# A change to a kernel

A Trainium2 kernel in raw Bass. Each change is traced through the code before it is run; then its result is given, and at the end why.

## The inputs

From the reference program:

~~~python
D_MODEL = 1024
BATCH = 1
SEQ = 256
DEPTH = 2
N_MIXERS = 2
N_MLSTM = (DEPTH + 1) // 2
N_HGRN = DEPTH // 2
CHUNK = 64
M_HEADS = 8
M_DV = D_MODEL // M_HEADS
M_DQK = M_DV // 2
M_QK = M_HEADS * M_DQK
M_V = M_HEADS * M_DV
M_PROJ = 2 * M_QK + 2 * M_V + 2 * M_HEADS
CONV_K = 4
IGATE_CAP = 15.0
HG_EXPAND = 128
HG_HEADS = D_MODEL // HG_EXPAND
HG_DK = HG_EXPAND
HG_DV = D_MODEL // HG_HEADS
HG_PROJ = 2 * HG_HEADS * HG_DK + 2 * D_MODEL
D_FF = 2816
N_EXPERTS = 8
TOP_K = 2
D_FF_EXPERT = D_FF // 2
EPS = 1e-6
NEG = -1e30
F_FLOOR = 1e-30
DEPTH_2 = 1
MEM_LEN = 256
MOBA_HEADS = 8
MOBA_HEAD_DIM = 64
MOBA_BLOCK = 256
MOBA_TOPK = 3
FOX_HEADS = 8
FOX_HEAD_DIM = 64
MEM_HEADS = 4
MEM_HEAD_DIM = 128
Q_BLOCK = 128
ROPE_THETA = 500000.0
ROPE_FRACTION_DIV = 4
N_BRANCHES = 3
D_FF_2 = ((-((-8 * D_MODEL) // 3)) + 255) // 256 * 256
NORM_EPS = 1e-6
MOBA_WIDTH = MOBA_HEADS * MOBA_HEAD_DIM
FOX_WIDTH = FOX_HEADS * FOX_HEAD_DIM
MEM_WIDTH = MEM_HEADS * MEM_HEAD_DIM
def setup_inputs(seed=0):
    out = dict(first_inputs(seed))
    for name, value in second_inputs(seed + 1).items():
        if name != "x":
            out[name + "_2"] = value
    return out
def setup_inputs(seed=0):
    import zlib
    import numpy as np
    out = dict(_drawn_inputs(seed))
    spreads = {}
    factors = {'norm1_w': 3.685,
     'norm2_w': 2.859,
     'm_i_bias': 8.0,
     'm_conv_b': 8.0,
     'm_norm_w': 6.537,
     'h_norm_w': 4.588,
     'g_q_moba_2': 4.199,
     'g_k_moba_2': 5.651,
     'g_q_fox_2': 4.697,
     'g_k_fox_2': 4.615,
     'g_q_mem_2': 8.0,
     'g_k_mem_2': 8.0,
     'g_mem_2': 5.847,
     'b_forget_2': 32.272}
    for name, (base, spread) in spreads.items():
        noise = np.random.default_rng([zlib.crc32(name.encode()), seed]).standard_normal(out[name].shape)
        drawn = base * np.exp(spread * noise) if base else spread * noise
        out[name] = jnp.asarray(drawn.astype(out[name].dtype))
    for name, factor in factors.items():
        out[name] = (out[name] * factor).astype(out[name].dtype)
    return out
~~~

## The kernel

This version passes the check below. Parts that the changes do not touch are left out, as marked.

~~~python
from contextlib import ExitStack
import numpy as np
import concourse.bass as bass
from concourse import mybir
SEQ, D = 256, 1024
KT = D // 128
TT = SEQ // 128
M_HEADS, M_DQK, M_DV = 8, 64, 128
M_QK, M_V = M_HEADS * M_DQK, M_HEADS * M_DV
H_HEADS, H_D = 8, 128
D_FF, N_EXPERTS = 2816, 8
D_GROUP = D_FF // 2
# ... lines 13 to 19 left out
N_RAW_E = 6
UNIT = 2048
LEVELS = 7
# ... lines 23 to 29 stand in the diff
NORMED = ((0, 0, A_D, 0, 0), (1, A_D, A_D, 0, 1), (3, 2 * A_D, A_D, 1, 0), (4, 3 * A_D, A_D, 1, 1),
          (6, 4 * A_D, C_D, 2, 0), (None, 4 * A_D + C_D, C_D, 2, 1))
N_NORMED = len(NORMED)
PAIR_HEADS = 2 + 2 + 1 + 2 + 2 + 1 + 2 + 1
PAIR_FFN = PAIR_HEADS + 2 + 1 + 2 + 2
PAIR_LEVELS = PAIR_FFN + 16 + 2 + 2
PAIR_MOE = PAIR_LEVELS + 2 + 2 + 1 + 2 + 1 + 2
# ... lines 37 to 63 left out
FEATURE_TPS = (2, 4, 6, 8, 10, 12, 20, 22)
QK_TPS = FEATURE_TPS[-2] - 7
FEATURE_PAIRS = (2, PAIR_HEADS + 1, PAIR_FFN - 1, PAIR_LEVELS - 1,
# ... lines 67 to 96 left out
def shape_constants():
    c = np.zeros((128, C_COLS), np.float32)
    c[:, C_ID:C_ID + 128] = np.eye(128)
    row, col = np.arange(128)[:, None], np.arange(128)[None, :]
# ... lines 101 to 103 left out
    half = rot // 2
# ... lines 105 to 115 left out
    c[:, C_RANK:C_RANK + 8] = 8 - np.arange(8)
    for lev in range(LEVELS):
# ... lines 118 to 124 stand in the diff
    ALU, ACT, AX = mybir.AluOpType, mybir.ActivationFunctionType, mybir.AxisListType
    ctx = ExitStack()
    with ctx:
        ctx.enter_context(nc.allow_non_contiguous_dma(reason="small parameters"))
        def sb(name, shape, dt=fp):
            return ctx.enter_context(nc.sbuf_tensor(name, shape, dt))
        def sem(name):
            return ctx.enter_context(nc.semaphore(name))
# ... lines 133 to 135 left out
        X = sb("X", [128, TT, D])
        AHL = sb("AHL", [128, KT, 2, SEQ], fr)
        AH, AL = AHL[:, :, 0, :], AHL[:, :, 1, :]
        HH = sb("HH", [128, 12, SEQ], fr)
        HL = sb("HL", [128, 12, SEQ], fr)
        acc = sb("acc", [128, 3, UNIT])
        GB = sb("GB", [128, 2, D])
        cst = sb("cst", [128, C_COLS])
# ... lines 144 to 149 stand in the diff
        cond = sb("cond", [128, KT])
        wsm = sb("wsm", [128, KT, 88])
        gains = sb("gains", [128, 4 * A_D + 2 * C_D])
        col = sb("col", [128, 304])
        crowded = sb("crowded", [128, 1], i32)
        with ExitStack() as plain:
            AF = plain.enter_context(nc.sbuf_tensor("AF", [128, KT, SEQ], fp))
            TS = plain.enter_context(nc.sbuf_tensor("TS", [128, TT, D], fp))
            Z = plain.enter_context(nc.sbuf_tensor("Z", [128, 10240], fp))
        t_high = sb("t_high", [128, TT, D], fr)
        t_low = sb("t_low", [128, TT, D], fr)
# ... lines 161 to 163 left out
        ps = ctx.enter_context(nc.psum_tensor("ps", [128, 8, 512], fp))
# ... lines 165 to 172 left out
        lgt = col[:, 136:152].rearrange("p (i e) -> p i e", i=TT)
        oh = col[:, 152:184].rearrange("p (w i e) -> p w i e", w=2, i=TT)
        lg2 = col[:, 184:200].rearrange("p (i e) -> p i e", i=TT)
        io8 = col[:, 200:208]
        mm2 = col[:, 208:224].rearrange("p (w i) -> p w i", w=8)
        scl = col[:, 224:232]
        slot_of = col[:, 272:292].rearrange("p (i e) -> p i e", i=TT)
        slot_cur = col[:, 292:296].rearrange("p (i x) -> p i x", i=TT)
        gate_cur = col[:, 296:300].rearrange("p (i x) -> p i x", i=TT)
        crowd_f = col[:, 300:301]
# ... lines 183 to 191 left out
        ps_free = sem("ps_free")
# ... lines 193 to 203 left out
        ts_ready, tp_done, a_ready = sem("ts_ready"), sem("tp_done"), sem("a_ready")
        small_mm = sem("small_mm")
# ... lines 206 to 210 left out
        h_act, h_vec, f_set, u_free = sem("h_act"), sem("h_vec"), sem("f_set"), sem("u_free")
        l_kq, l_mm, l_free = sem("l_kq"), sem("l_mm"), [sem("l_free0"), sem("l_free1")]
# ... lines 213 to 218 stand in the diff
        tokens_set, crowd_set = sem("tokens_set"), sem("crowd_set")
        pick_set, place_tp, place_set = sem("pick_set"), sem("place_tp"), sem("place_set")
        e_gather, e_high, e_in = sem("e_gather"), sem("e_high"), sem("e_in")
# ... lines 222 to 227 stand in the diff
                                                        sem("t_tp"), sem("t_pt"), sem("t_o"), sem("t_y"))
        g_tanh = sem("g_tanh")
# ... lines 230 to 233 left out
        qk = Z[:, 0:2048].rearrange("p (k t) -> p k t", k=KT)
# ... lines 235 to 246 left out
        def h_decay(j, c):
# ... lines 248 to 250 left out
            base = 2048 - (4096 >> j)
            return hb[:, base + c * n:base + (c + 1) * n]
        Y = tok(Z[:, 0:2048])
        sil = Z[:, 2048:3072].rearrange("p (b n) -> p b n", b=2)
        hid = Z[:, 3072:4096].rearrange("p (b n) -> p b n", b=2)
        fwb = GB[:, 0, :]
        late_sums = Z[:, 0:2048]
        e_hid = acc[:, 1, :].rearrange("p (b j n) -> p b j n", b=2, j=TT)
# ... lines 259 to 265 stand in the diff
        FIRST_BANK = 6
        raw_ffn = raw_at[0:N_RAW] + [Z[:, 4096 + UNIT * i:4096 + UNIT * (i + 1)] for i in range(3)]
        qkv = Z[:, 0:7168].rearrange("p (j i n) -> p j i n", j=7, i=TT)
        mkv = Z[:, 7168:9216].rearrange("p (j i n) -> p j i n", j=2, i=TT)
        prb = Z[:, 9216:10240].rearrange("p (b n) -> p b n", b=2)
# ... lines 271 to 290 left out
        class Walk:
# ... lines 292 to 313 left out
            def next_pair(self):
                p, b = self.pair, self.pb
                self.pair, self.pb = p + 1, (b + 1) % 4
                return p, 2 * b
# ... lines 318 to 330 left out
        LEAD = 2
# ... lines 332 to 336 left out
        def _(sp):
# ... lines 338 to 384 left out
            def half(w, names, e, side=lambda j: None):
# ... lines 386 to 458 left out
            sp.dma_start(out_rows[:, :, 0:512], X[:, :, 0:512]).then_inc(out_done, 16)
            for i in range(TT):
                sp.wait_ge(out_ready, i + 2)
                sp.dma_start(out_rows[:, i, 512:D], X[:, i, 512:D]).then_inc(out_done, 16)
            sp.wait_ge(out_done, 48)
        @block.gpsimd
        def _(pool):
            pool.memset(ones[:, :], 1.0).then_inc(ones_set, 1)
            pool.wait_ge(columns_in, 16)
            pool.tensor_copy(wsm[:, :, 32:40], wsm[:, :, 8:16]).then_inc(columns_set, 1)
# ... lines 469 to 471 left out
            pool.memset(Y, 0.0).then_inc(sum_clear, 1)
        @block.scalar
        def _(act):
            steps = [0]
            def link(ins):
                steps[0] += 1
                ins.then_inc(act_step, 1)
                act.wait_ge(act_step, steps[0])
            act.dma_start(cst[:, C_ID:C_ID + 128], t["shape_consts"][:, C_ID:C_ID + 128]).then_inc(cst_in, 16)
# ... lines 481 to 491 left out
            act.dma_start(X[:, :, :], t["x"][0].rearrange("(i p) n -> p i n", p=128)).then_inc(x_in, 16)
# ... lines 493 to 507 left out
            def root(n, c0=0):
# ... lines 509 to 511 left out
            halves_set = [0]
            def second_half(scale, shift=None, split=True):
                n = halves_set[0]
                halves_set[0] += 1
                act.wait_ge(tp_done, FEATURE_TPS[n])
                bank = 2 * (FEATURE_PAIRS[n] % 4)
                for k in range(4):
                    src = ps[:, bank + k // 2, SEQ * (k % 2):SEQ * (k % 2) + SEQ]
                    if shift is None:
                        ins = act.activation(AF[:, 4 + k, :], src, ACT.Identity, scale=scale[:, 4 + k:5 + k])
                    else:
                        ins = act.activation(AF[:, 4 + k, :], src, ACT.Identity, bias=shift[:, 4 + k:5 + k],
                                             scale=scale[:, 4 + k:5 + k])
                if split:
# ... lines 526 to 531 stand in the diff
                for q in qs:
                    act.wait_ge(tp_done, FEATURE_TPS[n] - 1 + q)
                    bank = 2 * ((FEATURE_PAIRS[n] - 1 + q) % 4)
                    for k in range(4):
                        kk = 4 * q + k
                        act.activation(AH[:, kk, :], ps[:, bank + k // 2, SEQ * (k % 2):SEQ * (k % 2) + SEQ], ACT.Identity,
                                       scale=scale if isinstance(scale, float) else scale[:, kk:kk + 1]).then_inc(f_high, 1)
# ... lines 539 to 603 left out
            def memory_high(bank, q):
                for k in range(4):
                    kk = 4 * q + k
                    ins = act.activation(AH[:, kk, :], ps[:, bank + k // 2, SEQ * (k % 2):SEQ * (k % 2) + SEQ], ACT.Identity,
                                         scale=vec[:, V_GMEM + kk:V_GMEM + kk + 1])
# ... lines 609 to 618 left out
            def expert(v, e, tiles, last=False):
                first = v.unit - LEAD
# ... lines 621 to 660 left out
            def two_experts(v, e, last=False):
                first = v.unit - LEAD
# ... lines 663 to 781 left out
            for slot in range(M_HEADS + 1):
                if slot in (3, 7):
                    output_gate(slot // 4)
                if slot < M_HEADS:
# ... lines 786 to 790 left out
                    act.activation(em[:, h % 2, 256:384], ps[:, bank, 256:384], ACT.Exp, bias=gcol[:, 1, h:h + 1],
                                   scale=-1.0).then_inc(m_exp, 1)
# ... lines 793 to 854 left out
            def forget_out(c):
# ... lines 856 to 863 left out
                for k in range(4 * c, 4 * c + 4):
                    one = slice(SEQ * k, SEQ * k + SEQ)
                    ins = act.activation(flatA[:, one], flatA[:, one], ACT.Identity, bias=lbc[:, k:k + 1],
                                         scale=lbc[:, 8 + k:9 + k])
# ... lines 868 to 905 left out
            def normed_high(c):
# ... lines 907 to 909 left out
                for k in range(4):
                    kk = 4 * c + k
                    act.activation(HH[:, kk, :], ps[:, bank + k // 2, SEQ * (k % 2):SEQ * (k % 2) + SEQ], ACT.Identity,
                                   scale=vec[:, V_HNORM + kk:V_HNORM + kk + 1]).then_inc(n_high, 1)
# ... lines 914 to 948 left out
            root(8, 8)
# ... lines 950 to 952 left out
            h_hi(19)
            w.depth = N_RAW_E
# ... lines 955 to 961 stand in the diff
                bank = 2 * ((PAIR_MOE - 5 + i) % 4)
                act.activation(t_high[:, i, :].rearrange("p (b n) -> p b n", b=2), ps[:, bank:bank + 2, :], ACT.Copy)\
                   .then_inc(t_split, 1)
            act.wait_ge(g_vec, 3)
# ... lines 966 to 973 stand in the diff
                    expert(w.after_groups(e, E_PAIRS), e, tiles)
                expert(w.after_groups(N_EXPERTS - 1, E_PAIRS), N_EXPERTS - 1, tiles, True)
            with act.If(crowd > 0):
# ... lines 977 to 985 left out
            def memory_out(c):
# ... lines 987 to 989 left out
                act.sem_inc(ps_free, 1)
# ... lines 991 to 1011 left out
            def block_out(j):
# ... lines 1013 to 1015 left out
                act.sem_inc(ps_free, 1)
            def transposed_out(n):
                b, which = NORMED[n][3:5]
                act.wait_ge(tp_done, QK_TPS + n)
# ... lines 1020 to 1023 left out
                act.sem_inc(ps_free, 1)
# ... lines 1025 to 1029 left out
            def fox_rows():
                act.wait_ge(fcum_set, 1)
                for h in range(A_HEADS):
                    ins = act.activation(fox_l[:, h, :], fcum, ACT.Identity, bias=cst[:, C_FOX + 10 + h:C_FOX + 11 + h],
                                         scale=cst[:, C_FOX + 2 + h:C_FOX + 3 + h])
                ins.then_inc(fox_set, 1)
            for j in range(7):
                hi(w)
                if j == 1:
                    act.wait_ge(g_vec, 4)
                    link(act.activation(frow[:, 2, :], frow[:, 1, :], ACT.Exp, scale=-1.0))
                    act.activation(frow[:, 2, :], frow[:, 2, :], ACT.Ln, bias=1.0).then_inc(g_act, 1)
# ... lines 1042 to 1052 left out
            def exponential(gh):
# ... lines 1054 to 1058 left out
                for k, (c0, n) in enumerate(((0, n0), (n0, 256))):
                    ins = act.activation(prb[:, gh % 2, c0:c0 + n], ps[:, bank, c0:c0 + n], ACT.Exp,
                                         bias=nmx[:, 2 * (gh % 2) + k:2 * (gh % 2) + k + 1], scale=dh ** -0.5,
                                         accum_out=rsum[:, 2 * (gh % 2) + k:2 * (gh % 2) + k + 1])
                ins.then_inc(t_exp, 1)
            def gate(u):
# ... lines 1065 to 1069 left out
                act.sem_inc(ps_free, 1)
# ... lines 1071 to 1090 left out
        def _(pe):
            w = Walk()
            stage = [0]
            def pair(w):
                p, bank = w.next_pair()
                at_least(pe, ps_free, p - 3)
                return bank
# ... lines 1098 to 1101 left out
            inputs, halves_in = [0], [0]
            def input_half(q):
                if halves_in[0] < 2 * inputs[0] and q == halves_in[0] % 2:
                    halves_in[0] += 1
                    pe.wait_ge(a_ready, halves_in[0])
            def t_unit(w, bank, n=256, between=lambda: None):
# ... lines 1108 to 1111 left out
                for f in range(n // 128):
# ... lines 1113 to 1115 left out
                        ins = three(ps[:, bank, SEQ * f:SEQ * (f + 1)], wh[:, k, 128 * f:128 * (f + 1)],
                                    wl[:, k, 128 * f:128 * (f + 1)], AH[:, k, :], AL[:, k, :], k == 0, k == KT - 1)
# ... lines 1118 to 1123 stand in the diff
                wh = whi[:, h, 0:KT * n].rearrange("p (k n) -> p k n", k=KT)
                wl = wlo[:, h, 0:KT * n].rearrange("p (k n) -> p k n", k=KT)
                for f in range(n // 128):
                    cut = slice(128 * f, 128 * (f + 1))
# ... lines 1128 to 1156 left out
            def keep_busy(w, n, bank=None):
                if bank is None:
                    at_least(pe, ps_free, w.pair - 3)
                    bank = 2 * w.pb
                for _ in range(n):
                    pe.matmul(ps[:, bank, 0:SEQ], ident, ones[:, :], start=True, stop=True)
            def transposes(w, before=0):
                stage[0] += 1
                keep_busy(w, before)
                for q in range(2):
                    pe.wait_ge(ts_ready, 2 * stage[0] - 1 + q)
# ... lines 1168 to 1172 left out
                    ins.then_inc(tp_done, 1)
            def new_input(whole=False):
                inputs[0] += 1
                if whole:
                    halves_in[0] = 2 * inputs[0]
                    pe.wait_ge(a_ready, halves_in[0])
# ... lines 1179 to 1611 left out
                    m_unit(w, out_banks[c], k0, 4, KT, HH, HL, by_tile=c == 1 and k0 == 4)
                    h_steps(16 + 2 * (k0 // 4) + c, 1)
# ... lines 1614 to 1667 stand in the diff
                expert(w.after_groups(N_EXPERTS - 1, E_PAIRS), N_EXPERTS - 1, tiles, True)
            with pe.If(crowd > 0):
# ... lines 1670 to 1682 left out
            def mixed_transposes(q):
                pe.wait_ge(ts_ready, 2 * stage[0] - 1 + q)
# ... lines 1685 to 1689 left out
                ins.then_inc(tp_done, 1)
# ... lines 1691 to 1694 left out
            def qk_transposes(n):
# ... lines 1696 to 1702 left out
                ins.then_inc(tp_done, 1)
            assert w.pair == PAIR_QKV
            for j in range(7):
# ... lines 1706 to 1710 left out
                if j == 0:
# ... lines 1712 to 1716 left out
                    ins.then_inc(small_mm, 1)
# ... lines 1718 to 1822 left out
            for q in range(2):
# ... lines 1824 to 1828 left out
                ins.then_inc(tp_done, 1)
# ... lines 1830 to 1840 left out
        def _(dve):
            steps = [0]
            def link_count(n):
                dve.sem_inc(vec_step, n)
            def link(ins):
                steps[0] = steps[0] + 1
                ins.then_inc(vec_step, 1)
                dve.wait_ge(vec_step, steps[0])
            def both(ins, s, n):
                ins.then_inc(s, 1)
                dve.wait_ge(s, n)
            def free(w, ins):
                w.next_pair()
                ins.then_inc(ps_free, 1)
                dve.wait_ge(ps_free, w.pair)
            def bank_of(w):
                return 2 * w.pb
            def lo(w, n=UNIT):
                s, _ = w.next_raw()
                u, h = w.next_unit()
                dve.wait_ge(w_hi, u + 1)
                dve.tensor_tensor(wlo[:, h, 0:n], w.at[s][:, 0:n], whi[:, h, 0:n].bitcast(fp), ALU.subtract)\
                   .then_inc(w_lo, 1)
# ... lines 1864 to 1888 left out
            def root(n, width, c0=0, first=None, whole=True):
                root_begin(n, width, c0, first)
                root_end(n, c0, whole)
            def root_begin(n, width, c0, first=None):
# ... lines 1893 to 1898 left out
                counts["root"] += 1
            def root_end(n, c0, whole=True):
                m, y, s = ms[:, c0:c0 + n], rs[:, c0:c0 + n], nt[:, c0:c0 + n]
                dve.wait_ge(root_out, counts["root"])
                link(dve.tensor_tensor(s, y, y, ALU.mult))
                link(dve.tensor_tensor(s, s, m, ALU.mult))
# ... lines 1905 to 1911 stand in the diff
                if by_parts:
                    first = nt[:, 2:4]
                    link(dve.tensor_scalar(first, ss[:, 0:2], 1.0 / D, EPS, ALU.mult, ALU.add))
                    counts["sq"] += 2
                    dve.wait_ge(sq_done, counts["sq"])
                    root(2, D, first=first, whole=whole)
# ... lines 1918 to 1927 left out
            def features_low(w, scale, qs=(0, 1), frees=(1, 1)):
                for q in qs:
                    counts["tp"] += 1
                    bank = bank_of(w)
                    for k in range(4):
                        kk = 4 * q + k
                        dve.wait_ge(f_high, counts["high"] + 2 * (k // 2) + 2)
# ... lines 1935 to 1938 left out
                    ins.then_inc(a_ready, 1)
                    counts["a"] += 1
                    dve.wait_ge(a_ready, counts["a"])
                    w.next_pair()
                    if frees[q]:
                        dve.sem_inc(ps_free, frees[q])
# ... lines 1945 to 1947 left out
            def to_features(w, scale, shift=None, split=True):
                for q in range(2):
                    counts["tp"] += 1
                    if q:
                        counts["half"] += 1
                        counts["set"] += 1
                        dve.wait_ge(half_set, counts["set"])
                        assert w.pair == FEATURE_PAIRS[counts["half"] - 1]
                        w.next_pair()
                        dve.sem_inc(ps_free, 1)
                        if split:
                            dve.tensor_tensor(AL[:, 4:8, :], AF[:, 4:8, :], AH[:, 4:8, :].bitcast(fp), ALU.subtract)\
                               .then_inc(a_ready, 1)
                            counts["a"] += 1
                        continue
                    dve.wait_ge(tp_done, counts["tp"])
                    bank = bank_of(w)
                    for k in range(4):
                        kk = 4 * q + k
                        src = ps[:, bank + k // 2, SEQ * (k % 2):SEQ * (k % 2) + SEQ]
                        if shift is None:
                            ins = dve.tensor_scalar(AF[:, kk, :], src, scale[:, kk:kk + 1], None, ALU.mult)
                        else:
                            ins = dve.tensor_scalar(AF[:, kk, :], src, scale[:, kk:kk + 1], shift[:, kk:kk + 1],
                                                    ALU.mult, ALU.add)
                    free(w, ins)
                    if not split:
                        continue
                    half_ = slice(4 * q, 4 * q + 4)
                    link(dve.tensor_copy(AH[:, half_, :], AF[:, half_, :]))
                    dve.tensor_tensor(AL[:, half_, :], AF[:, half_, :], AH[:, half_, :].bitcast(fp), ALU.subtract)\
                       .then_inc(a_ready, 1)
                    counts["a"] += 1
                if not split:
                    dve.sem_inc(a_ready, 2)
                    counts["a"] += 2
                dve.wait_ge(a_ready, counts["a"])
# ... lines 1985 to 2357 left out
            def heads_norm(c):
# ... lines 2359 to 2361 left out
                for i in range(TT):
                    half = TS[:, i, 512 * c:512 * c + 512].rearrange("p (h n) -> p h n", h=4)
# ... lines 2364 to 2453 left out
            dve.sem_inc(heads_done, 1)
# ... lines 2455 to 2463 left out
            columns_out(1)
            gates_out(1)
# ... lines 2466 to 2482 stand in the diff
            for which, src in ((0, lgt), (1, lg2)):
                link(dve.tensor_reduce(mm2[:, which, :], src, AX.X, ALU.max))
                link(dve.tensor_tensor(oh[:, which], src, over(mm2[:, which, :]), ALU.is_equal))
                link(dve.tensor_tensor(oh[:, which], oh[:, which], rank, ALU.mult))
                link(dve.tensor_reduce(mm2[:, 7, :], oh[:, which], AX.X, ALU.max))
# ... lines 2488 to 2510 stand in the diff
                for i in range(TT):
                    ins = dve.tensor_scalar(chosen[:, i, 0:128 * tiles], numbers[:, 0:128 * tiles], slot_cur[:, i, 0:1],
                                            None, ALU.is_equal)
                ins.then_inc(pick_set, 1)
            def choose_two(e):
                link(dve.tensor_copy(slot_cur, slot_of[:, :, bass.ds(2 * e, 2)]))
# ... lines 2517 to 2533 left out
            def memory_norm(j, at=(12, 13)):
                m, y, s = ms[:, 0:2], rs[:, 0:2], nt[:, 0:2]
                if j == 8:
                    counts["sq"] += 2
                    dve.wait_ge(sq_done, counts["sq"])
# ... lines 2539 to 2541 left out
                if j == 11:
                    dve.wait_ge(root_out, counts["root"])
# ... lines 2544 to 2565 left out
            def expert_low(v, n, tiles, last=False):
                for q in range(2):
                    dve.wait_ge(e_high, n + q + 1)
                    low, high = (a[:, 4 * q:4 * q + 4, 0:128 * tiles] for a in (AL, AH))
                    if last:
                        memory_low(bank_of(v), q)
                    else:
                        dve.tensor_tensor(low, features_of(bank_of(v), 4, tiles), high.bitcast(fp), ALU.subtract).then_inc(e_in, 1)
                    v.next_pair()
                    if last:
                        dve.wait_ge(kv_in, q + 1)
                    else:
                        dve.wait_ge(e_in, n + q + 1)
                    dve.sem_inc(ps_free, 1)
            def expert(v, e, tiles, last=False):
                first = v.unit - LEAD
                def product(c):
                    dve.wait_ge(e_silu, 3 * e + c + 1)
                    dve.wait_ge(w_used, first + 4 * c + 4)
# ... lines 2585 to 2591 left out
                    dve.sem_inc(ps_free, 2)
                def split(c):
# ... lines 2594 to 2651 left out
            def two_experts(v, e, last=False):
                first = v.unit - LEAD
                banks = [2 * ((v.pb + i) % 4) for i in range(E_PAIRS_2)]
                def product(x, c):
                    dve.wait_ge(e_silu, 6 * e + 3 * x + c + 1)
                    dve.wait_ge(w_used, first + 18 * x + 4 * c + 4)
# ... lines 2658 to 2661 left out
                    dve.sem_inc(ps_free, 2 if (x, c) == (1, 0) else 1)
                def split(x, c):
# ... lines 2664 to 2669 left out
                    if c != 1:
                        dve.sem_inc(ps_free, 2 if c == 0 else 1)
                def output_low(x, c):
# ... lines 2673 to 2677 left out
                    dve.sem_inc(ps_free, 1)
# ... lines 2679 to 2686 left out
                def next_low(q):
                    dve.wait_ge(e_high, 2 * e + 2 + q + 1)
                    if last:
                        memory_low(banks[E_GATHER[q]], q)
                        dve.wait_ge(kv_in, q + 1)
                        dve.sem_inc(ps_free, 1)
                        return
                    low, high = (a[:, 4 * q:4 * q + 4, :] for a in (AL, AH))
# ... lines 2695 to 2697 left out
                    dve.sem_inc(ps_free, 1)
                for x in range(2):
                    for j in range(LEAD, 18 + LEAD):
# ... lines 2701 to 2708 left out
                        if x == 0 and j == 3:
                            dve.wait_ge(place_set, e + 1)
                            dve.sem_inc(ps_free, 1)
# ... lines 2712 to 2734 left out
                                next_low(1)
                if not last:
# ... lines 2737 to 2743 stand in the diff
            link(dve.reciprocal(mm2[:, 5, :], mm2[:, 4, :]))
            link(dve.tensor_tensor(mm2[:, 6, :], mm2[:, 5, :], mm2[:, 3, :], ALU.mult))
# ... lines 2746 to 2755 stand in the diff
            def one_expert(e, last=False):
                steps[0] = base + e * LINKS
                dve.wait_ge(ps_free, w.pair + e * E_PAIRS)
                expert(w.after_groups(e, E_PAIRS), e, TT, last)
            def one_pair(e, last=False):
                steps[0] = base + e * LINKS
# ... lines 2762 to 2778 left out
            dve.tensor_tensor(X[:, :, 0:512], X[:, :, 0:512], Y[:, :, 0:512], ALU.add).then_inc(x_ready, 1)
            for i in range(TT):
                link(dve.tensor_tensor(Y[:, i, 512:D], Y[:, i, 512:D], GB[:, 1, 512:D], ALU.mult))
                dve.tensor_tensor(X[:, i, 512:D], X[:, i, 512:D], Y[:, i, 512:D], ALU.add).then_inc(x_ready, 1)
# ... lines 2783 to 2795 left out
            w.next_pair(), w.next_pair()
            lo(w)
            features_low(w, vec[:, V_GMIX:V_GMIX + 8], frees=(0, 2))
            dve.wait_ge(late_small, 11 * 16)
            link(dve.tensor_copy(fox_w_high, wsm[:, :, 48:88]))
            dve.tensor_tensor(fox_w_low, wsm[:, :, 48:88], fox_w_high.bitcast(fp), ALU.subtract).then_inc(fox_w_set, 1)
# ... lines 2802 to 2808 stand in the diff
            def forget_sums():
                dve.wait_ge(g_act, 4)
                link(dve.scalar_tensor_tensor(frow[:, 1, :], frow[:, 0, :], 0.0, frow[:, 2, :], ALU.min, ALU.subtract))
                link(dve.memset(fcum, 0.0))
                link(dve.tensor_tensor_scan(frow[:, 3, :], ones[0:40, :], frow[:, 1, :], 0.0, ALU.mult, ALU.add))
# ... lines 2814 to 2821 left out
            def norm_block(n):
                blk, g0, dh = NORMED[n][:3]
                counts["sq"] += 1
                dve.wait_ge(sq_done, counts["sq"])
                nh = 512 // dh
                a = (mkv[:, 0] if blk is None else qkv[:, blk]).rearrange("p i (h d) -> p i h d", d=dh)
                sq = GB[:, 0, :].rearrange("p (g d) -> p g d", d=dh)
# ... lines 2829 to 2966 left out
~~~

## The check

Each version is built for the chip and then run in the instruction-level simulator with its race detector on. The run must end, and the outputs must be finite and agree with the reference within bounds. A version can fail by a data race, a semaphore race, a deadlock, NaN or inf, wrong values, a read of memory that it has not written, or a refusal by the build. The simulator fills memory that was never written with NaN and refuses most reads of bytes that still belong to an earlier tile.

## Change 1, to the kernel above

~~~diff
--- before.py
+++ after.py
@@ -23,7 +23,8 @@
 V_NORM1, V_NORM2, V_C, V_CONVW, V_CONVB, V_MNORM, V_LB, V_HNORM, V_GMIX, V_GMEM, V_GFFN = \
     0, 16, 32, 40, 72, 80, 88, 96, 104, 112, 120
 C_ID, C_CAUSAL, C_CAUSALT, C_COS, C_SIN, C_FOX, C_RANK, C_LEVEL = 0, 128, 256, 384, 400, 416, 434, 448
-C_COLS = C_LEVEL + (LEVELS + 1) * 128
+C_PICK = C_LEVEL + (LEVELS + 1) * 128
+C_COLS = C_PICK + 8
 BRANCHES = ((0, A_HEADS, A_D, True, False), (A_HEADS, A_HEADS, A_D, True, True),
             (2 * A_HEADS, C_HEADS, C_D, False, False))
 QKV_ORDER = (0, 1, 3, 4, 6, 2, 5)
@@ -118,7 +119,8 @@
         b = 64 >> lev
         ok = (row // (2 * b) == col // (2 * b)) & (row % (2 * b) < b) & (col % (2 * b) >= b)
         c[:, C_LEVEL + 128 * lev:C_LEVEL + 128 * (lev + 1)] = ok
-    c[:, C_LEVEL + 128 * LEVELS:] = row == col
+    c[:, C_LEVEL + 128 * LEVELS:C_PICK] = row == col
+    c[:, C_PICK:C_PICK + 8] = row % 32 == np.arange(8)[None, :]
     return c
 def build(nc, t, out):
     fp, fr, bf, i32 = mybir.dt.float32, mybir.dt.float32r, mybir.dt.bfloat16, mybir.dt.int32
@@ -144,6 +146,9 @@
         ones = sb("ones", [128, SEQ])
         identb = sb("identb", [128, 128], bf)
         maskb = sb("maskb", [128, 2, 128], bf)
+        uptob = sb("uptob", [128, 128], bf)
+        onesb = sb("onesb", [128, 128], bf)
+        choiceb = sb("choiceb", [128, TT, 8], bf)
         vec = sb("vec", [128, 128])
         adab = sb("adab", [128, 96])
         mod = sb("mod", [128, 4, KT])
@@ -213,6 +218,7 @@
         n_ts, n_high, h_ready = sem("n_ts"), sem("n_high"), sem("h_ready")
         mem_in, sum_clear, fox_w_set = sem("mem_in"), sem("sum_clear"), sem("fox_w_set")
         half_set, hn_half, mod_set = sem("half_set"), sem("hn_half"), sem("mod_set")
+        dve_first, act_first = sem("dve_first"), sem("act_first")
         head_out = sem("head_out")
         tile_low, kv_in = sem("tile_low"), sem("kv_in")
         at_clear = sem("at_clear")
@@ -222,6 +228,7 @@
         e_silu, e_prod, e_tp, e_hidden = sem("e_silu"), sem("e_prod"), sem("e_tp"), sem("e_hidden")
         e_set, e_low, e_back = sem("e_set"), sem("e_low"), sem("e_back")
         e_hh, t_split, t_back = sem("e_hh"), sem("t_split"), sem("t_back")
+        parts_set = sem("parts_set")
         fcum_set, qk_ready, qk_set = sem("fcum_set"), sem("qk_ready"), sem("qk_set")
         fox_set = sem("fox_set")
         t_s, t_max, t_exp, t_p, t_tp, t_pt, t_o, t_y = (sem("t_s"), sem("t_max"), sem("t_exp"), sem("t_p"),
@@ -259,7 +266,7 @@
         e_out_h, e_out_l = tok(z_back[:, 0:2048]), tok(z_back[:, 2048:4096])
         chosen, place = tok(z_back[:, 4096:4608]), tok(z_back[:, 4608:5120])
         numbers = Z[:, 4096:4352]
-        upto = Z[:, 4352:4480]
+        logit_parts = Z[:, 4352:4608]
         raw_at = [raw[:, i, :] for i in range(N_RAW)] + [acc[:, 0, :], acc[:, 2, :], Z[:, 2048:4096]]
         first_at = [acc[:, 0, :], acc[:, 1, :], acc[:, 2, :], Z[:, 0:2048], Z[:, 4352:6400], Z[:, 6400:8448]]
         first_rows = Z[:, 8448:8960]
@@ -526,6 +533,15 @@
                     link(ins)
                     ins = act.activation(AH[:, 4:8, :], AF[:, 4:8, :], ACT.Copy)
                 ins.then_inc(half_set, 1)
+            def router_features(scale, shift):
+                n = halves_set[0]
+                halves_set[0] += 1
+                for q in range(2):
+                    act.wait_ge(tp_done, FEATURE_TPS[n] - 1 + q)
+                    bank = 2 * ((FEATURE_PAIRS[n] - 1 + q) % 4) + 1
+                    for k in (4 * q + 2, 4 * q + 3):
+                        act.activation(AF[:, k, :], ps[:, bank, SEQ * (k % 2):SEQ * (k % 2) + SEQ], ACT.Identity,
+                                       bias=shift[:, k:k + 1], scale=scale[:, k:k + 1]).then_inc(act_first, 1)
             def features_high(scale, qs=(0, 1)):
                 n = halves_set[0]
                 halves_set[0] += qs[-1]
@@ -955,7 +971,7 @@
             his(w, LEAD)
             first_squares(2)
             second_squares(2)
-            second_half(scl, mod[:, 2, :], split=False)
+            router_features(scl, mod[:, 2, :])
             act.dma_start(fwb, t["final_norm_w"].rearrange("(o n) -> o n", o=1).to_broadcast([128, D])).then_inc(late_in, 16)
             for i in range(TT):
                 act.wait_ge(t_back, i + 1)
@@ -966,8 +982,9 @@
             act.activation(mm2[:, 3, :], mm2[:, 2, :], ACT.Exp).then_inc(g_act, 1)
             act.wait_ge(crowd_set, 1)
             crowd = act.value_load(crowded[0:1, 0:1], min_val=0, max_val=1)
-            w.pair, w.pb = PAIR_MOE - 2, (PAIR_MOE - 2) % 4
+            w.pair, w.pb = PAIR_MOE - 3, (PAIR_MOE - 3) % 4
             expert_input(w, 0, TT)
+            w.next_pair()
             w.pair = PAIR_MOE
             def experts(tiles):
                 with act.Fori(0, N_EXPERTS - 1) as e:
@@ -1118,6 +1135,7 @@
                     if f == 0:
                         between()
                 ins.then_inc(w_used, 1)
+            early = [0]
             def t_unit_halves(w, bank, n):
                 u, h = w.next_unit()
                 pe.wait_ge(w_lo, u + 1)
@@ -1614,54 +1632,64 @@
             for n in (0, 1):
                 pe.wait_ge(l_free[n], (len(H_STEPS) + 1 - n) // 2)
             transposes(w, 11)
-            keep_busy(w, 4)
-            new_input(whole=True)
+            inputs[0] += 1
+            halves_in[0] = 2 * inputs[0]
             pe.wait_ge(late_small, 11 * 16)
-            bank = pair(w)
-            for i in range(TT):
-                for k in range(KT):
-                    ins = pe.matmul(ps[:, bank, 8 * i:8 * i + 8], AF[:, k, 128 * i:128 * (i + 1)], wsm[:, k, 40:48],
-                                    start=k == 0, stop=k == KT - 1)
+            logit_bank = pair(w)
+            base = early[0]
+            early[0] += 4
+            for n, k in enumerate((0, 2, 1, 3, 4, 6, 5, 7)):
+                pe.wait_ge(act_first if k % 4 > 1 else dve_first, base + 2 * (k // 4) + k % 2 + 1)
+                r = 32 * (n % 4)
+                ins = pe.matmul(ps[r:r + 32, logit_bank, 0:SEQ], wsm[:, k, 40:72], AF[:, k, :], start=n < 4, stop=n >= 4)
             ins.then_inc(small_mm, 1)
             back_banks = pair(w), pair(w)
-            for q, i in ((0, 0), (0, 1), (1, 0), (1, 1)):
+            def back_transposes(q, i):
                 for k in range(4 * q, 4 * q + 4):
                     ins = pe.transpose(ps[:, back_banks[i] + q, 128 * (k % 4):128 * (k % 4) + 128],
                                        AF[:, k, 128 * i:128 * (i + 1)], ident)
-                if q:
-                    ins.then_inc(t_back, 1)
+                return ins
+            back_transposes(0, 0)
+            back_transposes(0, 1)
+            pe.wait_ge(parts_set, 1)
+            for i in range(TT):
+                ins = pe.matmul(ps[:, logit_bank + 1, 8 * i:8 * i + 8], logit_parts[:, 128 * i:128 * (i + 1)],
+                                cst[:, C_PICK:C_PICK + 8], start=True, stop=True)
+            ins.then_inc(small_mm, 1)
+            back_transposes(1, 0).then_inc(t_back, 1)
+            back_transposes(1, 1).then_inc(t_back, 1)
+            keep_busy(w, 4)
             pe.wait_ge(tokens_set, 1)
-            bank = pair(w)
             for i in range(TT):
                 if i:
-                    pe.matmul(ps[:, bank, 8:16], ones[:, 0:128], lg2[:, 0, :], start=True, stop=False)
-                pe.matmul(ps[:, bank, 8 * i:8 * i + 8], upto, lg2[:, i, :], start=i == 0, stop=True)
+                    pe.matmul(ps[:, logit_bank, 8:16], onesb[:, :], choiceb[:, 0, :], start=True, stop=False)
+                pe.matmul(ps[:, logit_bank, 8 * i:8 * i + 8], uptob[:, :], choiceb[:, i, :], start=i == 0, stop=True)
             for i in range(TT):
-                ins = pe.matmul(ps[:, bank, 16:24], ones[:, 0:128], lg2[:, i, :], start=i == 0, stop=i == TT - 1)
+                ins = pe.matmul(ps[:, logit_bank, 16:24], onesb[:, :], choiceb[:, i, :], start=i == 0, stop=i == TT - 1)
             ins.then_inc(small_mm, 1)
             keep_busy(w, 4)
             pe.wait_ge(crowd_set, 1)
             crowd = pe.value_load(crowded[0:1, 0:1], min_val=0, max_val=1)
             pe.wait_ge(pick_set, 1)
-            gather_banks = pair(w), pair(w)
-            def gather_tile(q, k, i):
-                o = ps[:, gather_banks[q] + k // 2, SEQ * (k % 2):SEQ * (k % 2) + SEQ]
-                cut = slice(512 * q + 128 * k, 512 * q + 128 * (k + 1))
-                pe.matmul(o, t_high[:, i, cut], chosen[:, i, :], start=i == 0, stop=False)
-                return pe.matmul(o, t_low[:, i, cut], chosen[:, i, :], start=False, stop=i == TT - 1)
-            for i in range(TT):
-                if i:
-                    pe.wait_ge(tile_low, 1)
-                for q in range(2):
-                    for k in (0, 2):
-                        gather_tile(q, k, i)
+            gather_banks = []
             for q in range(2):
-                for k in (1, 3):
-                    gather_tile(q, k, 0)
-                    ins = gather_tile(q, k, 1)
+                gather_banks.append(pair(w))
+                for k in range(4):
+                    o = ps[:, gather_banks[q] + k // 2, SEQ * (k % 2):SEQ * (k % 2) + SEQ]
+                    for i in range(TT):
+                        pe.matmul(o, t_high[:, i, 512 * q + 128 * k:512 * q + 128 * (k + 1)], chosen[:, i, :],
+                                  start=k % 2 == 0 and i == 0, stop=False, skip_group_check=True)
+            for q in range(2):
+                for i in range(TT):
+                    if q == 0:
+                        pe.wait_ge(tile_low, i + 1)
+                    for k in range(4):
+                        o = ps[:, gather_banks[q] + k // 2, SEQ * (k % 2):SEQ * (k % 2) + SEQ]
+                        ins = pe.matmul(o, t_low[:, i, 512 * q + 128 * k:512 * q + 128 * (k + 1)], chosen[:, i, :],
+                                        start=False, stop=i == TT - 1, skip_group_check=True)
                 ins.then_inc(e_gather, 1)
+            w.next_pair()
             assert w.pair == PAIR_MOE
-            keep_busy(w, 3)
             def experts(tiles):
                 with pe.Fori(0, N_EXPERTS - 1) as e:
                     expert(w.after_groups(e, E_PAIRS), e, tiles)
@@ -1905,7 +1933,7 @@
                 link(dve.tensor_scalar(s, s, -0.5, 1.5, ALU.mult, ALU.add))
                 if whole:
                     link(dve.tensor_tensor(y, y, s, ALU.mult))
-            counts = dict(half=0, set=0, high=0, root=0, sq=0, ts=0, tp=0, a=0)
+            counts = dict(half=0, set=0, high=0, first=0, root=0, sq=0, ts=0, tp=0, a=0)
             def row_scales(by_parts, whole=True):
                 counts["sq"] += 2
                 dve.wait_ge(sq_done, counts["sq"])
@@ -2466,17 +2494,34 @@
             first_out = w.unit - 4
             w.depth = N_RAW_E
             lo(w)
+            dve.tensor_scalar(uptob[:, :], cst[:, C_CAUSALT:C_CAUSALT + 128], 0.0, None, ALU.is_equal)
+            dve.tensor_copy(onesb[:, :], ones[:, 0:128])
+            dve.tensor_tensor_scan(numbers, ones[:, :], ones[:, :], 0.0, ALU.mult, ALU.add)
+            dve.memset(slot_of, 0.0)
             out_matrix(w, first_out, 4)
             norm_scale(mod[:, 3, :], vec[:, V_NORM2 + 8:V_NORM2 + 16])
             normalise(X, True)
-            to_features(w, scl, mod[:, 2, :], split=False)
-            dve.tensor_scalar(upto, cst[:, C_CAUSALT:C_CAUSALT + 128], 0.0, None, ALU.is_equal)
-            dve.tensor_tensor_scan(numbers, ones[:, :], ones[:, :], 0.0, ALU.mult, ALU.add)
-            dve.memset(slot_of, 0.0)
-            lo(w)
+            assert w.pair == FEATURE_PAIRS[counts["half"]] - 1
+            stage = counts["half"]
+            counts["half"] += 1
+            for q in range(2):
+                counts["tp"] += 1
+                dve.wait_ge(tp_done, FEATURE_TPS[stage] - 1 + q)
+                for k in (4 * q, 4 * q + 1):
+                    dve.tensor_scalar(AF[:, k, :], ps[:, 2 * ((w.pb + q) % 4), SEQ * (k % 2):SEQ * (k % 2) + SEQ],
+                                      scl[:, k:k + 1], mod[:, 2, k:k + 1], ALU.mult, ALU.add).then_inc(dve_first, 1)
+            counts["first"] += 4
+            counts["a"] += 2
+            dve.wait_ge(dve_first, counts["first"])
+            dve.wait_ge(act_first, counts["first"])
+            w.next_pair(), w.next_pair()
+            dve.sem_inc(ps_free, 2)
+            dve.sem_inc(a_ready, 2)
             dve.wait_ge(small_mm, 2)
             bank = bank_of(w)
-            free(w, dve.tensor_copy(lgt, ps[:, bank, 0:16].rearrange("p (i e) -> p i e", i=TT)))
+            dve.tensor_copy(logit_parts, ps[:, bank, 0:SEQ]).then_inc(parts_set, 1)
+            dve.wait_ge(small_mm, 3)
+            link(dve.tensor_copy(lgt, ps[:, bank + 1, 0:16].rearrange("p (i e) -> p i e", i=TT)))
             def over(a):
                 return a.rearrange("p (i o) -> p i o", o=1).to_broadcast([128, TT, N_EXPERTS])
             rank = cst[:, C_RANK:C_RANK + 8].rearrange("p (o e) -> p o e", o=1).to_broadcast([128, TT, N_EXPERTS])
@@ -2488,23 +2533,18 @@
                 link(dve.tensor_tensor(oh[:, which], rank, over(mm2[:, 7, :]), ALU.is_equal))
                 if which == 0:
                     link(dve.scalar_tensor_tensor(lg2, oh[:, 0], -BIG, lgt, ALU.mult, ALU.add))
-            both(dve.tensor_tensor(lg2, oh[:, 0], oh[:, 1], ALU.add), tokens_set, 1)
+            both(dve.tensor_tensor(choiceb[:, :, :], oh[:, 0], oh[:, 1], ALU.add), tokens_set, 1)
             dve.tensor_tensor(mm2[:, 2, :], mm2[:, 1, :], mm2[:, 0, :], ALU.subtract).then_inc(g_vec, 1)
             def tokens_low(i, bank):
                 dve.wait_ge(t_split, i + 1)
                 return dve.tensor_tensor(t_low[:, i, :].rearrange("p (b n) -> p b n", b=2), ps[:, bank:bank + 2, :],
                                          t_high[:, i, :].bitcast(fp).rearrange("p (b n) -> p b n", b=2), ALU.subtract)
-            free(w, tokens_low(0, bank_of(w)))
-            second_tile = bank_of(w)
-            w.next_pair()
-            dve.wait_ge(small_mm, 3)
-            bank = bank_of(w)
-            dve.tensor_tensor(slot_of[:, :, 0:8], ps[:, bank, 0:16].rearrange("p (i e) -> p i e", i=TT), lg2, ALU.mult)
-            w.next_pair()
-            dve.tensor_reduce(mm2[:, 0, 0:1], ps[:, bank, 16:24], AX.X, ALU.max).then_inc(ps_free, 1)
-            dve.wait_ge(ps_free, w.pair - 1)
-            both(dve.tensor_scalar(crowded[:, :], mm2[:, 0, 0:1], 128.0, None, ALU.is_gt), crowd_set, 1)
-            link(dve.tensor_scalar(crowd_f, mm2[:, 0, 0:1], 128.0, None, ALU.is_gt))
+            dve.wait_ge(small_mm, 4)
+            dve.tensor_tensor(slot_of[:, :, 0:8], ps[:, bank, 0:16].rearrange("p (i e) -> p i e", i=TT), choiceb[:, :, :],
+                              ALU.mult)
+            free(w, dve.tensor_reduce(mm2[:, 6, 0:1], ps[:, bank, 16:24], AX.X, ALU.max))
+            both(dve.tensor_scalar(crowded[:, :], mm2[:, 6, 0:1], 128.0, None, ALU.is_gt), crowd_set, 1)
+            link(dve.tensor_scalar(crowd_f, mm2[:, 6, 0:1], 128.0, None, ALU.is_gt))
             def choose(e, tiles):
                 cut = slice(e, e + 1) if isinstance(e, int) else bass.ds(e, 1)
                 link(dve.tensor_copy(slot_cur[:, :, 0:1], slot_of[:, :, cut]))
@@ -2737,7 +2777,16 @@
                     next_low(1)
                     add_back(1, 1)
             choose_first()
-            both(tokens_low(1, second_tile), tile_low, 1)
+            for i in range(TT):
+                both(tokens_low(i, bank_of(w)), tile_low, i + 1)
+                w.next_pair()
+                dve.sem_inc(ps_free, 1)
+            lo(w)
+            dve.wait_ge(sum_clear, 1)
+            dve.wait_ge(crowd_set, 1)
+            crowd = dve.value_load(crowded[0:1, 0:1], min_val=0, max_val=1)
+            expert_low(w, 0, TT)
+            w.next_pair()
             dve.sem_inc(ps_free, 1)
             dve.wait_ge(g_act, 3)
             link(dve.tensor_scalar(mm2[:, 4, :], mm2[:, 3, :], 1.0, None, ALU.add))
@@ -2746,10 +2795,6 @@
             link(dve.tensor_tensor(lgt, oh[:, 0], over(mm2[:, 5, :]), ALU.mult))
             link(dve.tensor_tensor(lg2, oh[:, 1], over(mm2[:, 6, :]), ALU.mult))
             link(dve.tensor_tensor(gates[:, :, 0:8], lgt, lg2, ALU.add))
-            dve.wait_ge(sum_clear, 1)
-            dve.wait_ge(crowd_set, 1)
-            crowd = dve.value_load(crowded[0:1, 0:1], min_val=0, max_val=1)
-            expert_low(w, 0, TT)
             assert w.pair == PAIR_MOE
             LINKS = 2
             base, before = steps[0], dict(counts)
@@ -2802,7 +2847,7 @@
             lo(w)
             def forget_first():
                 dve.wait_ge(late_small, 11 * 16)
-                dve.wait_ge(small_mm, 4)
+                dve.wait_ge(small_mm, 5)
                 bank = bank_of(w)
                 free(w, dve.tensor_scalar(frow[:, 0, :], ps[0:40, bank, 0:SEQ], bias8[0:40, 3:4], None, ALU.add))
                 both(dve.scalar_tensor_tensor(frow[:, 1, :], frow[:, 0, :], -1.0, frow[:, 0, :], ALU.mult, ALU.max), g_vec, 4)
~~~

### Trace

1. The hunks in order.
 - Constants: `C_PICK` adds 8 columns to `cst`, with ones where `row % 32` equals the column.
 - SBUF: `uptob`, `onesb` (bf16 [128,128]) and `choiceb` (bf16 [128,2,8]) are added. Semaphores `dve_first`, `act_first` and `parts_set` are added. `upto` is replaced by `logit_parts = Z[:, 4352:4608]`.
 - ACT: `router_features` replaces `second_half(..., split=False)`. The gather pairs move to `PAIR_MOE - 3`, followed by one skipped pair.
 - PE: logits go to four partition quadrants, then a pick matmul follows. The slot counts share `logit_bank`. The gather runs all high products, then all low ones.
 - DVE: three setup writes and a memset come earlier. Half of AF is written here. `tokens_low` for both tiles moves behind `choose_first()`, as do `lo(w)`, `value_load` and `expert_low`. `forget_first` waits for `small_mm` 5.

2. Are the pairs still consistent? Let T = PAIR_MOE - 8. PE takes T, T+1 (transposes), T+2 (logits), T+3 and T+4 (back), T+5 and T+6 (gather), and skips T+7, so `assert w.pair == PAIR_MOE` holds. ACT's split uses `(PAIR_MOE-5+i) % 4`, which is T+3 and T+4. Its gather starts at PAIR_MOE-3, which is T+5. DVE advances two pairs, then one by `free`, two in the `tokens_low` loop, two in `expert_low`, and one more, ending at T+8. All agree.

3. Can `ps_free` block for ever? PE's pair T+5 needs T+2 frees, given by `dve.sem_inc(ps_free, 2)`. T+6 needs T+3, given by `free(w, dve.tensor_reduce(...))` after `small_mm` 4, which PE issues before the gather. The later frees reach T+4, T+5, T+6, T+7 and T+8. No cycle appears here.

4. AF production: does each logit product wait for its own row? The order is k = 0, 2, 1, 3, 4, 6, 5, 7. DVE targets for k = 0, 1, 4, 5 are 1, 2, 3, 4. ACT targets for k = 2, 3, 6, 7 are 1, 2, 3, 4. Both producers increment in exactly that order. DVE reads the even bank of each pair and ACT the odd one (`... % 4) + 1`), after `tp_done`, so the two readers never share a bank.

5. Logit accumulation: n = 0..3 start at partitions 0, 32, 64 and 96 with `start=True`, and n = 4..7 add in the same quadrants. The Trainium skill's PSUM page says that `first_mm` clears the bank only over the quadrants written, so four open groups in one bank do not harm each other. The stationary `wsm[:, k, 40:72]` has 32 columns. Columns 48:72 lie in the block 48:88 around the fox weights, which DVE's `fox_w_high` copy also reads behind the same `late_small` 176, so they are covered.

6. Does the pick sum properly? `logit_parts` holds expert e's partial at partitions e, 32+e, 64+e and 96+e. `cst[:, C_PICK:C_PICK+8]` sums those four and multiplies the fox rows by zero. PE waits `parts_set` before reading it, and the output goes to `logit_bank + 1`, while the copy came from `logit_bank`. The load of `cst` past C_ID+128 is in left-out lines, so whether it covers the new columns cannot be read here.

7. Slot counts: the even bank is rewritten only after `tokens_set`, which follows DVE's copy. Columns 8:16 start with the `onesb` product and add the `uptob` one; columns 0:8 are complete by then. Counts in bf16 operands of 0 and 1 are exact with fp32 accumulation. `uptob` and `onesb` are written on DVE well ahead of the instruction that posts `tokens_set`, on the strict FIFO queue. `small_mm` runs 2, 3, 4, then fox gives 5, matching the new wait.

8. The early `numbers` write covers Z[4096:4352] and `logit_parts` reaches 4608. Earlier users of those columns are in left-out lines; nothing printed shows one still live.

9. t_high and AF: both are 8192 bytes, and the `plain` stack closes before `t_high` is allocated, so `t_high` seems to lie on AF. ACT writes `t_high[:, 0]` after `t_back` 1, which is posted by `back_transposes(1, 0)`. By then both q = 0 transposes and all logits have been issued ahead of it on PE, and matmuls complete in order. Tile 1 waits for `t_back` 2. The overwriting is ordered.

10. Gather banks: k = 0 starts and clears its bank; k = 1 in the same bank has clear bits and overwrites on i = 0, then adds. k = 2 and 3 do the same in the next bank. The low products add everywhere. The bit logic is right.

11. What orders the high products behind the writes of `t_high`? The writer is ACT, `act.activation(t_high[:, i, :]..., ACT.Copy)` with `.then_inc(t_split, 1)`. The reader is PE, `pe.matmul(o, t_high[:, i, ...], chosen[:, i, :], ...)`, for q = 0, k = 0, i = 0 and then i = 1. PE's waits before it are `small_mm`'s partner `tokens_set`, `crowd_set`, `pick_set`, and `ps_free` at T+2 and T+3. None is `t_split`. `pe.wait_ge(tile_low, i + 1)` stands only in the second loop, ahead of `t_low`.

12. Could a DVE signal carry the order? In the old code `free(w, tokens_low(0, ...))` waited for `t_split` 1 before `pick_set`, and i = 1 sat behind `tile_low`. Now DVE runs `small_mm` 4, the `slot_of` product, the `free`, `crowd_set`, then `choose_first()`, and only afterwards `tokens_low`. The printed `choose` copies slots, compares with `numbers` and posts `pick_set`; it waits for no ACT result. The body of `choose_first` is left out, but nothing printed in its path touches `t_split`. The last ACT signal DVE took is `act_first` 4, which precedes the split. The T+3 and T+4 frees, which do imply `t_split`, come after, and PE does not need them for T+6.

13. So PE's read of `t_high` and ACT's write are unordered. In time ACT may usually finish, since DVE's routing chain is long; a slow ACT would leave old AF data under the read. A race detector needs no such timing.

14. The rest: `tokens_low` and `tile_low` count 1 then 2; `mm2[:, 6]` is free until the gates are formed; `lg2` is rewritten by linked operations. New space is 576 bytes per partition, small.

15. Forecast: the ACT write of `t_high` against the PE gather read, with no wait on `t_split`, is the fault expected first, on every schedule as an ordering fault. The remaining doubt is the unseen body of `choose_first`; the `cst` load is a lesser one.

Verdict before the run: it fails with a data race (chance of passing: 20 in 100).

### Result

The version failed with a data race.

~~~text
RaceCondition: Single-core race (core 0)
READ(t_high) without proper synchronization with prior op WRITE(t_high) which is Activation instruction #283, but this READ is only synchronized with Activation instructions through #281.
Prior Instruction I-1261 : ACT Activation wait:S[t_back]>=1 out=[dt.float32r@t_high_set:[[2048, 128], [1, 1024]]] in=[dt.float32@ps_set+1024:[[4096, 128], [1, 1024]], 0, 1, 0] func=ActivationFunctionType.Copy  update:S[t_split]++1
Current Instruction I-6096 :  PE Matmult wait:S[ps_free]>=44 out=[dt.float32@ps_set+3072:[[4096, 128], [1, 256]]] in=[dt.float32r@z_back_set+4096:[[5120, 128], [1, 256]], dt.float32r@t_high_set:[[2048, 128], [1, 128]]] start_tensor_calc=True stop_tensor_calc=False tile_size=(128, 128) tile_position=(0, 0) 
~~~

## Trying a fix

Steps 11 to 13 found this fault. The message's I-1261 is ACT's `Copy` into `t_high[:, 0]`, Activation #283, and I-6096 is PE's first high gather product, ordered only through #281. Its `ps_free` 44 is T+2, so T is 42. PE needs `t_split` 2.

~~~diff
--- before.py
+++ after.py
@@ -1672,4 +1672,5 @@
             crowd = pe.value_load(crowded[0:1, 0:1], min_val=0, max_val=1)
             pe.wait_ge(pick_set, 1)
+            pe.wait_ge(t_split, TT)
             gather_banks = []
             for q in range(2):
~~~

ACT posts `t_split` with each write of `t_high`, so a wait for 2 orders every high product. ACT needs only `t_back`, posted earlier by PE, so no cycle forms. Nothing printed counts `t_split` elsewhere, and DVE's waits for 1 and 2 remain. The bank and pair counts agree through `PAIR_MOE`. The doubt is a second fault hidden behind this one, in the moved `lo(w)` and `expert_low` or in left-out lines. Chance of passing: 84 in 100.

The patched version passed the check.

The pass confirms that waiting for both `t_split` posts orders the high products behind ACT's writes; the patched version was not run on a chip. The patch cures the fault. It gives up one small overlap: tile 0's first product now also waits for tile 1's copy, which the next product needs anyway. The low products already follow `t_split` through `tile_low`, and no other printed place needs mending.

## Why change 1 failed

The deciding rule is from the Trainium skill's overview: engines run in parallel, and only semaphores order them. Before the change, tile 0 was protected by `free(w, tokens_low(0, bank_of(w)))`, whose `t_split` wait came before `pick_set`, and tile 1 by `tile_low`. A chip could multiply old bytes whenever ACT is late; not run.

The trace in hindsight. Steps 11 and 12 decided it: they found no `t_split` wait on PE and no DVE signal that carries one. Two statements are off. Step 1 says that `tokens_low` for both tiles, `value_load` and `expert_low` move behind `choose_first()`; of these only tile 0's `tokens_low` and `lo(w)` do, since the old code already ran the others after it, and `value_load` and `expert_low` in fact move ahead of the gates. Step 11 lists "`ps_free` at T+2 and T+3" before the first read; with T = 42 that read waits for 44, T+2, and the wait for 45 comes before q = 1. The other sums recount: eight pairs, four products per producer, `small_mm` 5, and 256 + 256 + 32 + 32 = 576 bytes. The result settles the doubt about the left-out `choose_first`: it carries no order from the write of tile 0. Step 6's `cst` load and step 8's earlier users of Z rested on left-out lines; the patched version keeps both and passes. Step 9's overlay was hedged with "seems".

To carry over. When a helper that waits on another engine's semaphore is moved later, check each reader that got its order through that helper: here PE read `t_high` with its `t_split` order supplied only by DVE's earlier `tokens_low`.
